# A change to a kernel

A Trainium2 kernel in Tile for eight cores. Each change is traced through the code before it is run; then its result is given, and at the end why.

## The inputs

From the reference program:

~~~python
D_MODEL = 1024
BATCH = 1
SEQ = 512
DEPTH = 2
D_MIX = 2 * D_MODEL
M_HEADS = 4
M_HEAD_DIM = D_MIX // 4 // M_HEADS
M_WIDTH = M_HEADS * M_HEAD_DIM
M_CONV = 4
M_CHUNK = 128
S_WIDTH = D_MIX // 2
S_HEAD_DIM = 64
S_HEADS = S_WIDTH // S_HEAD_DIM
S_GROUPS = 4
S_STATE = 128
S_CONV = 4
S_CHUNK = 128
C_WIDTH = D_MIX - M_WIDTH - S_WIDTH
C_KERNEL = 31
D_FF = ((8 * D_MODEL // 3 + 255) // 256) * 256
RMS_EPS = 1e-6
LN_EPS = 1e-5
M_INIT_LOG = -1e30
IN_SIZES = (M_WIDTH, M_WIDTH, M_WIDTH, M_WIDTH, M_HEADS, M_HEADS,
            S_WIDTH, S_WIDTH + 2 * S_GROUPS * S_STATE, S_HEADS, 2 * C_WIDTH)
D_IN_PROJ = sum(IN_SIZES)
kernel_name = "hybrid_mlstm_ssd_convmodule_macaron"
_first_inputs = setup_float32
_narrow_inputs = setup_float32
~~~

The reference program's inputs, by name, type and shape, before any split over the cores:

~~~text
x: bfloat16 [1, 512, 1024]
ffn1_norm: bfloat16 [2, 1024]
ffn1_w_gate: bfloat16 [2, 1024, 2816]
ffn1_w_up: bfloat16 [2, 1024, 2816]
ffn1_w_down: bfloat16 [2, 2816, 1024]
mix_norm: bfloat16 [2, 1024]
w_in: bfloat16 [2, 1024, 6168]
w_out: bfloat16 [2, 2048, 1024]
mlstm_conv_w: bfloat16 [2, 4, 1024]
mlstm_conv_b: bfloat16 [2, 1024]
mlstm_gate_b: bfloat16 [2, 8]
mlstm_norm: bfloat16 [2, 512]
ssd_conv_w: bfloat16 [2, 4, 2048]
ssd_conv_b: bfloat16 [2, 2048]
ssd_dt_bias: bfloat16 [2, 16]
ssd_a_log: bfloat16 [2, 16]
ssd_d: bfloat16 [2, 16]
ssd_norm: bfloat16 [2, 1024]
cm_conv_w: bfloat16 [2, 31, 512]
cm_conv_b: bfloat16 [2, 512]
cm_ln_g: bfloat16 [2, 512]
cm_ln_b: bfloat16 [2, 512]
ffn2_norm: bfloat16 [2, 1024]
ffn2_w_gate: bfloat16 [2, 1024, 2816]
ffn2_w_up: bfloat16 [2, 1024, 2816]
ffn2_w_down: bfloat16 [2, 2816, 1024]
final_norm: bfloat16 [1024]
~~~

## The kernel

This version passes the check below. Parts that the changes do not touch are left out, as marked.

~~~python
import concourse.bass as bass
from concourse import mybir
from concourse.kernels.custom_comms import mesh
F32 = mybir.dt.float32
BF = mybir.dt.bfloat16
I32 = mybir.dt.int32
AF = mybir.ActivationFunctionType
ALU = mybir.AluOpType
AX = mybir.AxisListType
GROUPS = [list(range(8))]
D, FF, DEPTH, HT, TOK = 1024, 2816, 2, 256, 32
FS = FF // 8
KD = D // 128
LEAD = (10.0, 10.0, 10.0, 10.0, 10.0, 10.0, 10.0)
HOT = 20.0
FILL = 0.6
RS = False
MANUAL = {getattr(mybir.EngineType, n) for n in ("PE", "SP", "DVE", "Activation", "Pool")}
def input_shard_spec():
    a = ("core_a", "core_b", "hbm")
    col = (None, None, a)
    row = (None, a, None)
    dim1 = (None, a)
    return {
        "ssd_norm": dim1, "mlstm_norm": dim1, "cm_ln_g": dim1, "cm_ln_b": dim1, "cm_conv_b": dim1,
        "cm_conv_w": col, "ssd_dt_bias": dim1, "ssd_a_log": dim1, "ssd_d": dim1,
        "ffn1_w_gate": col, "ffn1_w_up": col, "ffn1_w_down": row,
        "ffn2_w_gate": col, "ffn2_w_up": col, "ffn2_w_down": row,
    }
class View:
    def __init__(self, root, key, chain=()):
        self.root, self.key, self.chain = root, key, chain
    def _v(self, m, *a, **k):
        return View(self.root, self.key, self.chain + ((m, a, k),))
    def __getitem__(self, i):
        return self._v("__getitem__", i)
    def rearrange(self, *a, **k):
        return self._v("rearrange", *a, **k)
    def unsqueeze(self, *a):
        return self._v("unsqueeze", *a)
    def to_broadcast(self, *a):
        return self._v("to_broadcast", *a)
    def bitcast(self, *a):
        return self._v("bitcast", *a)
    def dyn(self, fn):
        return self._v("__getitem__", fn)
    def part(self, k):
        return View(self.root, (self.key, k), self.chain)
    def get(self):
        x = self.root.real()
        for m, a, k in self.chain:
            x = x[a[0]() if callable(a[0]) else a[0]] if m == "__getitem__" else getattr(x, m)(*a, **k)
        return x
class Tile(View):
    def __init__(self, pool, shape, dtype, name, tag, bufs, handle=None):
        super().__init__(self, self)
        self.make = (pool, shape, dtype, name, tag, bufs)
        self.handle, self.tag, self.bufs = handle, tag, bufs
        self.pre = False
        self.slot = None if handle is not None else (id(pool), tag)
    def real(self):
        if self.handle is None:
            pool, shape, dtype, name, tag, bufs = self.make
            self.handle = pool.tile(shape, dtype, name=name, tag=tag, bufs=bufs)
        return self.handle
class Psum(Tile):
    banks = None
    def bank(self):
        return self.places[self.index % self.bufs][0]
    def __init__(self, places, shape, dtype, tag):
        super().__init__(None, shape, dtype, tag, tag, len(places))
        self.places, self.slot = places, tag
        self.banks = Psum.banks
    def real(self):
        _, shape, dtype, *_ = self.make
        n = 1
        for d in shape[1:]:
            n *= d
        bank, off = self.places[self.index % self.bufs]
        bank = self.banks[bank]
        words = n if dtype == F32 else n // 2
        x = bank[:, off:off + words]
        if dtype != F32:
            x = x.bitcast(dtype)
        if len(shape) > 2:
            names = "abcd"[:len(shape) - 1]
            x = x.rearrange(f"p ({' '.join(names)}) -> p {' '.join(names)}", **{c: d for c, d in zip(names, shape[1:])})
        return x
class Op:
    __slots__ = ("eng", "cost", "run", "reads", "writes", "dma", "h", "preds", "succs", "level", "start", "end", "left", "stream", "banks", "stage", "hot",
                 "pull")
    def __init__(self, eng, cost, run, reads, writes, dma, h):
        self.eng, self.cost, self.run, self.reads, self.writes, self.dma, self.h = eng, cost, run, reads, writes, dma, h
        self.stage, self.hot = Program.stage, Program.hot
LAT = {"V": 0.12, "A": 0.14, "T": 0.22, "G": 0.0, "S": 0.0}
class Program:
    stage, hot = 0, 0
    def __init__(self):
        self.ops, self.h, self.group = [], 0, None
    def add(self, eng, cost, run, reads, writes, dma=None):
        self.cut()
        op = Op(eng, cost, run, reads, writes, dma, self.h)
        self.ops.append(op)
        return op
    def cut(self):
        g, self.group = self.group, None
        if g:
            calls = g[4]
            def run():
                for f, a, k in calls:
                    f()(*[x.get() if isinstance(x, View) else x for x in a],
                        **{n: x.get() if isinstance(x, View) else x for n, x in k.items()})
            self.ops.append(Op("T", g[1], run, g[2], [g[0]], None, self.h))
    def mm(self, f, a, k, cost, also=()):
        out = a[0].key
        if self.group and self.group[0] is not out:
            self.cut()
        if not self.group:
            self.group = [out, 0.0, [], None, []]
        g = self.group
        g[1] += cost
        for x in list(a[1:]) + list(also):
            if x.key not in g[2]:
                g[2].append(x.key)
        g[4].append((f, a, k))
    def call(self, eng, f, a, k, cost):
        out = k.get("out", a[0] if a else None)
        writes = [out.key] + ([k["accum_out"].key] if "accum_out" in k else [])
        reads = [x.key for x in list(a[1:]) + [v for n, v in k.items() if n not in ("out", "accum_out")] if isinstance(x, View)]
        def run():
            f()(*[x.get() if isinstance(x, View) else x for x in a],
                **{n: x.get() if isinstance(x, View) else x for n, x in k.items()})
        return self.add(eng, cost, run, reads, writes)
    def order(self, bias):
# ... lines 135 to 181 left out
        dma, ticks, fill, landed = 7.6, {}, [], {}
        def tensor(t, cols):
            while cols > 1e-6:
                n = int((t + 8.7) // 3.4133)
                rate = 1200.0 if ticks.get(n - 1, 0) < 3060 else 2400.0 if ticks.get(n - 2, 0) < 3060 else 1950.0
                c = min(cols, max(((n + 1) * 3.4133 - 8.7 - t) * rate, 0.01))
                ticks[n] = ticks.get(n, 0) + c
                t, cols = t + c / rate, cols - c
            return t
# ... lines 191 to 194 left out
        while ready:
# ... lines 196 to 252 left out
            if o.dma is not None:
# ... lines 254 to 258 left out
                if o.eng == "G":
                    landed[o.stream] = o.end
            for x in first.get(o, ()):
                owners.setdefault(x.slot, []).append(x)
                if isinstance(x, Psum):
                    live[x.bank()] += 1
            for x in {base(k) for k in list(o.reads) + list(o.writes)}:
                remaining[x] -= 1
                tend[x] = max(tend.get(x, 0.0), o.end)
                if isinstance(x, Psum) and not remaining[x]:
                    live[x.bank()] -= 1
            out.append(o)
            for p in o.succs:
                p.left -= 1
                if not p.left:
                    ready.append(p)
        assert len(out) == len(ops)
        self.makespan = max(o.end for o in out)
        return sorted(fill + out, key=lambda o: o.start)
def bias(o):
    return LEAD[o.stage] * (o.h == 0) + HOT * o.hot
class Engine:
    def __init__(self, k, eng, name):
        self.k, self.eng, self.name = k, eng, name
    def __getattr__(self, m):
        f = lambda: getattr(getattr(self.k.nc, self.name), m)
        if self.eng == "T":
            return lambda *a, n=256, also=(), **k: self.k.prog.mm(f, a, k, 0.02 if n < 48 else n * 0.131 / 256, also)
        return lambda *a, c=0.1, **k: self.k.prog.call(self.eng, f, a, k, c)
class Kernel:
    def __init__(self, tc, ins, outs):
        self.tc, self.nc, self.ins, self.out = tc, tc.nc, ins, outs[0]
    def run(self):
        tc = self.tc
        with (
            tc.sbuf_pool(name="wts", bufs=1) as self.wp,
            tc.sbuf_pool(name="cst", bufs=1) as self.cp,
            tc.sbuf_pool(name="ex", bufs=1) as self.xp,
            tc.sbuf_pool(name="act", bufs=2) as self.sp,
            tc.psum_pool(name="ps", bufs=1) as self.ps,
        ):
            self.body()
    def t(self, shape, dt, name, tag=None, bufs=1, pool=None):
        return Tile(pool or self.sp, shape, dt, name, tag or name, bufs)
    def mm_ps(self, shape=None, dt=F32):
        h = self.prog.h & 1
        return Psum([(2 * h + i, 0) for i in range(2)], shape or [128, 512], dt, f"mm{h}")
    def sm_ps(self, shape, dt=F32):
        h = self.prog.h & 1
        return Psum([(4 + 2 * h, 0), (5 + 2 * h, 0), (4 + 2 * h, 256)], shape, dt, f"sm{h}")
    def xs_ps(self, n):
        h = self.prog.h & 1
        return Psum([(5 + 2 * h, 256 + 32 * i) for i in range(4)], [128, n], F32, f"xs{h}")
    def xp_ps(self):
        return Psum([(7, 384 + 64 * i) for i in range(2)], [128, 80], BF, "xp")
    def fixed(self, shape, dt, name, avail=0.0):
        x = Tile(None, None, None, None, None, 1, self.cp.tile(shape, dt, name=name))
        x.avail = avail
        return x
    def constants(self):
        nc, cp = self.nc, self.cp
        g = nc.gpsimd
        ones = cp.tile([128, 128], F32, name="ones")
        g.memset(ones[:], 1.0)
        self.identf = cp.tile([128, 128], F32, name="identf")
        g.affine_select(out=self.identf[:], in_=ones[:], compare_op=ALU.is_equal, fill=0.0, base=0,
                        pattern=[[-1, 128]], channel_multiplier=1)
        self.identb = cp.tile([128, 128], BF, name="identb")
        nc.vector.tensor_copy(self.identb[:], self.identf[:])
        self.ident2 = cp.tile([128, 64], BF, name="ident2")
        nc.vector.tensor_add(self.ident2[:], self.identf[:, 0:64], self.identf[:, 64:128])
        self.triu = cp.tile([128, 128], F32, name="triu")
        g.affine_select(out=self.triu[:], in_=ones[:], compare_op=ALU.is_ge, fill=0.0, base=0,
                        pattern=[[1, 128]], channel_multiplier=-1)
        self.onesf = ones
        zero = cp.tile([128, 128], F32, name="zero")
        g.memset(zero[:], 0.0)
        self.mpos = cp.tile([128, 128], F32, name="mpos")
        g.affine_select(out=self.mpos[:], in_=zero[:], compare_op=ALU.is_ge, fill=1e30, base=0,
                        pattern=[[1, 128]], channel_multiplier=-1)
        self.mneg = cp.tile([128, 128], F32, name="mneg")
        g.affine_select(out=self.mneg[:], in_=zero[:], compare_op=ALU.is_ge, fill=-1e30, base=0,
                        pattern=[[1, 128]], channel_multiplier=-1)
        self.low = cp.tile([128, 256], F32, name="low")
        g.memset(self.low[:], -1e30)
        self.onesD = cp.tile([128, 128], BF, name="onesD")
        g.memset(self.onesD[:], 1.0 / D)
        self.onesb = cp.tile([128, 256], BF, name="onesb")
        g.memset(self.onesb[:], 1.0)
        self.epsr = cp.tile([1, 128], F32, name="epsr")
        g.memset(self.epsr[:], 1e-6)
        self.lnscale = cp.tile([128, 1], F32, name="lnscale")
        g.memset(self.lnscale[:], -0.5 * 4.852030263919617)
        self.vh = nc.vector.partition_id() // 2
        for n in ("identf", "identb", "ident2", "triu", "onesf", "mpos", "mneg", "low", "onesD", "onesb", "epsr", "lnscale"):
            setattr(self, n, Tile(None, None, None, None, None, 1, getattr(self, n)))
    def dma(self, out, in_, cost, gate, hold, **k):
        nc = self.nc
        def run():
            if hold:
                nc.sync.dma_start(out=self.gt[:], in_=gate.get())
            nc.sync.dma_start(out=out.get(), in_=in_(), **k)
        self.prog.add("S", 0.4, run, [gate.key], [out.key], cost)
    def load_ffn(self, l, w, early=None):
        ins = self.ins
        t, q = {}, []
        for n in ("gate", "up"):
            t[n] = Tile(self.wp, [128, KD, FS], BF, f"w{w}{n}", f"w{w}{n}", 1)
            src = ins[f"ffn{w}_w_{n}"][l].rearrange("(k p) f -> p k f", p=128)
            for k in range(0, KD, 4):
                q.append((t[n][:, k:k + 4, :], lambda src=src, k=k: src[:, k:k + 4, :], 1.07, {}))
        t["down"] = Tile(self.wp, [128, 3, D], BF, f"w{w}down", f"w{w}down", 1)
        dn = ins[f"ffn{w}_w_down"][l]
        q.append((t["down"][:, 0:2, :], lambda: dn[0:256, :].rearrange("(k p) c -> p k c", p=128), 1.6, {}))
        q.append((t["down"][0:96, 2, :], lambda: dn[256:352, :], 0.6, {}))
        return t, q
    def load_mix(self, l):
# ... lines 376 to 380 left out
        wt = Tile(self.wp, [128, KD, 260], BF, f"wt{l}", f"wt{l}", 1)
        for dst, o, off, n in (
            (wt, 192, 1024 + pid * 64, 64), (wt, 0, 1536 + pid * 64, 64), (wt, 64, 2056 + pid * 128, 128),
            (wt, 256, 2048 + hd, 1), (wt, 257, 2052 + hd, 1), (wt, 258, 5128 + pid * 2, 2),
# ... lines 385 to 400 left out
    def load_norms(self):
        nc, ins = self.nc, self.ins
        r = self.cp.tile([56, 128], BF, name="nrows")
        for o, n in ((0, "ffn1_norm"), (16, "mix_norm"), (32, "ffn2_norm")):
            nc.scalar.dma_start(out=r[o:o + 16, :], in_=ins[n].rearrange("l (k p) -> (l k) p", p=128))
        nc.scalar.dma_start(out=r[48:56, :], in_=ins["final_norm"].rearrange("(k p) -> k p", p=128))
        return r
    def load_rows(self):
        nc, cp, ins = self.nc, self.cp, self.ins
        pid, hd = self.pid, self.hd
        def d(out, in_, **k):
            key = self.rw[[n for n, x in tiles.items() if x is out[0]][0]].key
            dst = out[1]
            self.prog.add("S", 0.42, lambda: nc.sync.dma_start(out=dst, in_=in_, **k), [], [key], 0.03)
        r = cp.tile([12, 5, 128], BF, name="rows")
        rc = cp.tile([32, 128], BF, name="rowc")
        nc.vector.memset(r[:], 0.0)
        nc.vector.memset(rc[:], 0.0)
        b = cp.tile([128, 2, 6], BF, name="pb")
        dd = cp.tile([128, 2], BF, name="dd")
        cb = cp.tile([1, 2, 64], BF, name="cb")
# ... lines 422 to 430 left out
        one = lambda a: a.rearrange("p g h c -> p g (h c)")
# ... lines 432 to 453 left out
    def prep_norms(self, r):
        pt = self.xp_ps()[:, 0:56]
        self.T.transpose(pt[:], r[:], self.identb[0:56, 0:56], n=32)
        self.gains = self.fixed([128, 56], F32, "gains")
        self.V.tensor_scalar(self.gains[:], pt[:], 0.375, None, ALU.mult)
    def prep(self):
        rw, V, A, T = self.rw, self.V, self.A, self.T
# ... lines 461 to 482 left out
    def prep_layer(self, l):
        rw, V, A, p = self.rw, self.V, self.A, self.pp[l]
        cols, cc = p["half"][0].root, self.ccol
        for j in range(5):
            for t in range(5):
                c = 4 * l + t if t < 4 else 8 + l
                A.activation(p["dg"][j][:, t, :], self.identb[:], AF.Copy, scale=cols[:, j, c:c + 1], c=0.29)
        for i in range(4):
            V.tensor_mul(p["cd"][:, 4 * i:4 * i + 4, :], self.ident2[:].unsqueeze(1).to_broadcast([128, 4, 64]),
                         cc[:, 16 * l + 4 * i:16 * l + 4 * i + 4].unsqueeze(2).to_broadcast([128, 4, 64]), c=0.33)
        V.tensor_mul(p["dD"][:], self.identb[:], rw["dd"][:, l:l + 1].to_broadcast([128, 128]), c=0.2)
    def rsqrt(self, v, y, n, w):
        V = self.V
        V.tensor_scalar(y.bitcast(I32), v.bitcast(I32), -0.5, 1597463007.0, ALU.mult, ALU.add)
        t = self.t([128, w], F32, f"nrt{n}", bufs=2)[:]
        V.tensor_mul(t, y, y)
        V.tensor_mul(t, t, v)
        V.scalar_tensor_tensor(t, t, -10.0 / 3, t, ALU.add, ALU.mult)
        V.scalar_tensor_tensor(y, t, 5.0, y, ALU.add, ALU.mult)
    def collective(self, kind, out, src, stream, dma):
        def run():
            if kind == "rs":
                mesh.tile_mesh_einops_device(self.tc, out.get(), src.get(), reduce="R p S f -> S p f", op=ALU.add,
                                             replica_groups=GROUPS, stream=stream)
            elif kind == "a2a":
                mesh.tile_mesh_alltoall_device(self.tc, out.get(), src.get(), replica_groups=GROUPS, stream=stream)
            else:
                mesh.tile_mesh_allgather_device(self.tc, out.get(), src.get(), "R P F -> S P R F", replica_groups=GROUPS,
                                                stream=stream)
        op = self.prog.add("G", 0.05, run, [src.key], [out.key], dma)
        op.stream, op.pull = stream, kind == "rs"
    def rms(self, h, sq):
        st = self.xs_ps(TOK)
        for k in range(KD):
            self.T.matmul(st[:], self.onesD[:], sq[:, k, :], start=k == 0, stop=False, n=32)
        self.T.matmul(st[:], self.epsr[:], self.onesf[0:1, 0:TOK], start=False, stop=True, n=32)
        y = self.t([128, TOK], F32, f"ny{h}", bufs=2)
        self.rsqrt(st[:], y[:], f"n{h}", TOK)
        return y
    def square(self, h, xf):
        sq = self.t([128, KD, TOK], BF, f"sq{h}")
        self.A.activation(sq[:], xf[:], AF.Square, c=0.31)
        return sq
    def normed(self, h, xf, g):
        sq = self.square(h, xf)
        self.sq = sq
        xg = self.t([128, KD, TOK], F32, f"xg{h}")
        self.V.tensor_mul(xg[:], xf[:], g.unsqueeze(2).to_broadcast([128, KD, TOK]), c=0.34)
        y = self.rms(h, sq)
        xn = self.t([128, KD, TOK], BF, f"xn{h}")
        self.V.tensor_mul(xn[:], xg[:], y[:].unsqueeze(1).to_broadcast([128, KD, TOK]), c=0.34)
        return xn
    def share(self, h, xf, g):
        xn = self.normed(h, xf, g)
        t = self.t([128, 8, KD * TOK], BF, f"xnT{h}", pool=self.xp)
        self.collective("ag", t[:], xn[:].rearrange("p k t -> p (k t)"), f"s{h}", 1.46)
        self.release(t[0:1, 0, 0:16], self.next(5))
        return t[:].rearrange("p r (k t) -> p r k t", k=KD)
    def release(self, src, q):
        for i, (dst, s, cost, k) in enumerate(q):
            self.dma(dst, s, cost, src, i == 0, **k)
    def exchange(self, h, send):
        if RS:
            rv = self.t([128, KD * TOK], BF, f"rv{h}", pool=self.xp)
            self.collective("rs", rv[:], send[:], f"s{h}", 2.91)
        else:
            rv = self.t([128, 8, KD * TOK], BF, f"rv{h}", pool=self.xp)
            self.collective("a2a", rv[:], send[:], f"s{h}", 1.46)
        return rv
    def reduce(self, h, rv, xf):
        ps = rv
        if not RS:
            ps = self.mm_ps([128, KD * TOK])
            for r in range(8):
                self.T.matmul(ps[:], self.identb[:], rv[:, r, :], start=r == 0, stop=r == 7)
        xo = self.t([128, KD, TOK], F32, f"xres{h}", bufs=2)
        self.V.tensor_add(xo[:].rearrange("p k t -> p (k t)"), ps[:], xf[:].rearrange("p k t -> p (k t)"), c=0.34)
        return xo
    def new_send(self, h):
        return self.t([128, 8, KD * TOK], BF, f"send{h}", pool=self.xp)
    def last_send(self, send, m, ps, scale):
        o = send[:].rearrange("p s (k t) -> p k s t", k=KD)[:, m]
        i = ps[:, 0:HT].rearrange("p (s t) -> p s t", s=8)
        if m == KD - 2:
            self.A.activation(o, i, AF.Copy, scale=scale, c=0.26)
        else:
            self.V.tensor_scalar(o, i, scale, None, ALU.mult, c=0.34)
    def put_send(self, send, m, ps, scale, eng):
        o = send[:].rearrange("p s (k t) -> p k s t", k=KD)[:, m:m + 2]
        i = ps[:].rearrange("p (k s t) -> p k s t", k=2, s=8)
        if eng == 0:
            self.A.activation(o, i, AF.Copy, scale=scale, c=0.48)
        else:
            self.V.tensor_scalar(o, i, scale, None, ALU.mult, c=0.6)
    def ffn(self, h, xT, w):
        V, A, T = self.V, self.A, self.T
        hid = [self.t([128, HT], BF, f"hid{h}{m}") for m in range(3)]
        for m in range(3):
            M = 128 if m < 2 else 96
            if m < 2:
                ps = self.mm_ps()
                gu = [ps[:, 0:HT], ps[:, HT:2 * HT]]
            else:
                gu = [self.mm_ps([128, HT])[:], self.mm_ps([128, HT])[:]]
            th = self.t([128, HT], F32, f"fth{h}", tag=f"yu_{h}")
            gs = self.t([128, HT], F32, f"fgs{h}", tag=f"tu_{h}")
            for j, n in enumerate(("gate", "up")):
                o = gu[j][0:M].rearrange("p (r t) -> p r t", r=8)
                for k in range(KD):
                    T.matmul(o, w[n][:, k, m * 128:m * 128 + M], xT[:, :, k, :], start=k == 0, stop=k == KD - 1)
                self.prog.cut()
            A.activation(th[0:M], gu[0][0:M], AF.Tanh, scale=0.5, c=0.26)
            V.scalar_tensor_tensor(gs[0:M], th[0:M], 1.0, gu[0][0:M], ALU.add, ALU.mult, c=0.34)
            V.tensor_mul(hid[m][0:M], gs[0:M], gu[1][0:M], c=0.34)
        send = self.new_send(h)
        for m in list(range(0, KD - 2, 2)) + [KD - 2, KD - 1]:
            ps = self.mm_ps()
            n = 2 if m < KD - 2 else 1
            for j in range(n):
                for k in range(3):
                    K = 128 if k < 2 else 96
                    T.matmul(ps[:, j * HT:(j + 1) * HT], w["down"][0:K, k, (m + j) * 128:(m + j + 1) * 128],
                             hid[k][0:K], start=k == 0, stop=k == 2)
            if n == 2:
                self.put_send(send, m, ps, 0.25, int(m == 2))
            else:
                self.last_send(send, m, ps, 0.25)
        return self.exchange(h, send)
    def plan(self, l, h):
        if l == 0 and h == 0:
            self.wts[0, 2], a = self.load_ffn(0, 2)
            self.wts[1, 1], b = self.load_ffn(1, 1)
            return a, b, []
        if l == 0:
            self.wts[1, 0], q = self.load_mix(1)
            self.rest = list(self.rest) + q
            return [], [], self.next(5)
        if h == 0:
            self.wts[1, 2], a = self.load_ffn(1, 2)
            return [], a, []
        return [], [], []
    def next(self, n):
        q, self.rest = self.rest[:n], self.rest[n:]
        return q
    def mixer(self, l, h, xT, w, S):
        V, A, T = self.V, self.A, self.T
        base = h * HT
        sm = lambda n, s: self.t([128, *s], F32, f"{n}_{h}")
        G = self.t([128, 2, 4], F32, f"G_{h}")
        th = self.t([128, 2, 192], F32, f"toz_{h}")
# ... lines 633 to 636 left out
        loads = self.plan(l, h)
# ... lines 638 to 663 left out
        R = sm("R", [2, 3])
# ... lines 665 to 671 left out
        def proj(g):
            ps = self.mm_ps()
            for j in range(2):
                m = 2 * g + j
                o = ps[:, j * HT:(j + 1) * HT].rearrange("p (r t) -> p r t", r=8)
                for k in range(KD):
                    T.matmul(o, w["wf"][m][:, k, :], xT[:, :, k, :], start=k == 0, stop=k == KD - 1)
                self.prog.cut()
            n = 2 if g < 2 else 1
            if g == 2:
                tb = self.t([128, HT], F32, f"tb_{h}", tag=f"tu_{h}")
                A.activation(tb[0:64], ps[64:128, HT:2 * HT], AF.Tanh, scale=0.5, c=0.26)
                V.scalar_tensor_tensor(us.part(h)[0:64, 30 + base:30 + base + HT], tb[0:64], 1.0, ps[0:64, HT:2 * HT],
                                       ALU.add, ALU.mult, c=0.34)
            A.copy(xin.part((g, h))[:, 2 * g:2 * g + n, 3 + base:3 + base + HT],
                   ps[:, 0:n * HT].rearrange("p (j t) -> p j t", j=n), c=0.05 + 0.215 * n)
            if g == 2:
                A.copy(us.part(h)[64:128, 29 + base:29 + base + HT], us.part(h)[0:64, 30 + base:30 + base + HT], c=0.26)
        def conv(g):
            n = 2 if g < 2 else 1
            pv = self.mm_ps()
            for j in range(n):
                m = 2 * g + j
                o = pv[:, j * HT:(j + 1) * HT]
                for t in range(4):
                    T.matmul(o, p["dg"][m][:, t, :], xin.part((g, h))[:, m, base + t:base + t + HT], start=t == 0, stop=False,
                             also=(xin.part((g, 0)),))
                T.matmul(o, p["dg"][m][:, 4, :], self.onesb[:], start=False, stop=True)
                self.prog.cut()
            tq = sm("tq", [512])
            A.activation(tq[:, 0:n * HT], pv[:, 0:n * HT], AF.Tanh, c=0.25 * n)
            V.scalar_tensor_tensor(fo[:, 2 * g:2 * g + n, :].rearrange("p j t -> p (j t)"), tq[:, 0:n * HT], 1.0,
                                   pv[:, 0:n * HT], ALU.add, ALU.mult, c=0.3 * n)
        proj(0)
        proj(1)
        pc = self.xs_ps(9).rearrange("p (c s) -> p c s", c=3)
        T.matmul(pc[:, 0, :], self.triu[:], R[:, 0, :], start=True, stop=True, n=32)
        T.matmul(pc[:, 1, :], self.onesf[:, 0:128], R[:, 0, :], start=True, stop=False, n=32)
        T.matmul(pc[:, 1, :], self.triu[:], R[:, 1, :], start=False, stop=True, n=32)
        if h == 0:
            for c in range(2):
                T.matmul(pc[:, 2, :], self.onesf[:, 0:128], R[:, c, :], start=c == 0, stop=c == 1, n=32)
        Q = sm("Q", [2, 4])
        V.tensor_sub(Q[:, :, 3:4], G[:, :, 0:1], pc[:, 0:2, 0:1])
        V.tensor_copy(Q[:, :, 0:3], pc[:, 0:2, :])
        NQ = sm("NQ", [2, 2])
        V.tensor_scalar(NQ[:], Q[:, :, 1:3], -1.0, None, ALU.mult)
        if h == 0:
            lastc = sm("lastc", [3])
            V.tensor_copy(lastc[:], pc[:, 2, :])
        proj(2)
        prow = lambda j, dst: [T.transpose(dst[:, c * 128:(c + 1) * 128], Q[:, c, j:j + 1].to_broadcast([128, 128]),
                                           self.identf[:], n=300) for c in range(2)]
        pcr = self.sm_ps([128, 256])
        prow(3, pcr[:])
        pcs = [self.sm_ps([128, 256]) for r in range(2)]
        for r in range(2):
            prow(1 + r, pcs[r][:])
        M = sm("M", [256])
        V.tensor_tensor_scan(M[:], pcr[:], self.low[:], S["m"][:] if h else -1e30, ALU.max, ALU.max, c=0.6)
        conv(0)
        wd = sm("wd", [2, 128])
        V.tensor_add(wd[:], M[:].rearrange("p (b t) -> p b t", b=2), self.mpos[:, 0:128].unsqueeze(1).to_broadcast([128, 2, 128]), c=0.34)
        ld = sm("ld", [2, 2, 128])
        for r in range(2):
            V.tensor_add(ld[:, r], pcs[r][:].rearrange("p (b t) -> p b t", b=2),
                         self.mneg[:, 0:128].unsqueeze(1).to_broadcast([128, 2, 128]), c=0.34)
        wT, LT = sm("wT", [384]), sm("LT", [2, 384])
        A.activation(wT[:, 0:128], wd[:, 0, :], AF.Exp, scale=-1.0, bias=Q[:, 0, 3:4], c=0.27)
        A.activation(wT[:, 128:256], M[:, 128:256], AF.Exp, scale=-1.0, bias=Q[:, 0, 3:4], c=0.27)
        A.activation(wT[:, 256:384], wd[:, 1, :], AF.Exp, scale=-1.0, bias=Q[:, 1, 3:4], c=0.27)
        conv(1)
        for r in range(2):
            A.activation(LT[:, r, 128:256], pcs[r][:, 128:256], AF.Exp, bias=NQ[:, 0, r:r + 1], c=0.27)
        for r in range(2):
            A.activation(LT[:, r, 0:128], ld[:, r, 0, :], AF.Exp, bias=NQ[:, 0, r:r + 1], c=0.27)
            A.activation(LT[:, r, 256:384], ld[:, r, 1, :], AF.Exp, bias=NQ[:, 1, r:r + 1], c=0.27)
        pmc = self.xs_ps(2).unsqueeze(2)
        for c in range(2):
            T.matmul(pmc[:, c, :], M[0:1, c * 128:(c + 1) * 128], self.onesf[0:1, 0:1], start=True, stop=True, n=32)
        mt = sm("mt", [2, 1])
        V.tensor_add(mt[:], Q[:, :, 0:1], pmc[:])
        fl = sm("fl", [2, 1])
        A.activation(fl[:], mt[:], AF.Exp, scale=-1.0)
        if h == 0:
            X1 = sm("X1", [2, 3])
            V.tensor_scalar(X1[:, :, 0:1], Q[:, :, 3:4], M[:, 255:256], None, ALU.subtract)
            V.tensor_sub(X1[:, :, 1:3], lastc[:, 1:3].unsqueeze(1).to_broadcast([128, 2, 2]), Q[:, :, 1:3])
            A.activation(X1[:], X1[:], AF.Exp)
            V.tensor_add(S["m"][:], lastc[:, 0:1], M[:, 255:256])
            V.tensor_mul(X1[:, :, 1:3], X1[:, :, 1:3], dt[:])
            V.tensor_scalar(S["ma"][:], S["m"][:], self.lnscale[:], None, ALU.add)
        else:
            at = sm("at", [2, 1])
            A.activation(at[:], pmc[:], AF.Exp, scale=-1.0, bias=S["ma"][:])
            ecs = sm("ecs", [2, 2])
            A.activation(ecs[:], Q[:, :, 1:3], AF.Exp)
        conv(2)
        self.release(fo[0:1, 4, 0:16], loads[2])
        q, k_, xs, B, C = (fo[:, j, :] for j in range(5))
        Z = self.t([128, 2, 256], BF, f"Z_{h}")
        ST = self.t([128, 2, 4], F32, f"ST_{h}")
        junk = self.t([128, 128], BF, f"junk_{h}")
        pu = self.sm_ps([128, 2, 64])
        for c in range(2):
            T.matmul(pu[:, c, :], self.onesb[0:1, 0:128], p["cb"], start=True, stop=False, n=64)
            for j in range(16):
                T.matmul(pu[:, c, :], us.part(h)[:, base + c * 128 + 2 * j:base + c * 128 + 2 * j + 128], p["cd"][:, j, :],
                         start=False, stop=j == 15, n=64, also=(us.part(0),))
        for c in range(2):
            A.activation(Z[:, c, 192:256], pu[:, c, :], AF.Copy, accum_out=ST[:, c, 2:3], c=0.2)
# ... lines 783 to 799 left out
        X = self.t([128, 2, 128], BF, f"X_{h}")
# ... lines 801 to 803 left out
        SW = self.t([128, 384], BF, f"SW_{h}")
        V.scalar_tensor_tensor(SW[:], pS[:, 0:384], 128.0 ** -0.5, wT[:], ALU.mult, ALU.mult, c=0.47)
        MT = self.t([128, 2, 384], BF, f"MT_{h}")
# ... lines 807 to 829 left out
        py = self.sm_ps([128, 2, 128])
        for c in range(2):
            T.matmul(py[:, c, :], xs[:, c * 128:(c + 1) * 128], p["dD"][:], start=True, stop=False, n=128)
            for r in range(2):
                o = py[:, c, r * 64:(r + 1) * 64]
                T.matmul(o, MT[:, r, c * 128:(c + 1) * 128], X[:, 0, r * 64:(r + 1) * 64], start=False, stop=c == 0 and r == 1, n=64)
                if c:
                    T.matmul(o, MT[:, r, 256:384], X[:, 1, r * 64:(r + 1) * 64], start=False, stop=r == 1, n=64)
        num = sm("num", [2, 65])
        if h:
            V.tensor_add(num[:], ti[:], ph[:], c=0.2)
        else:
            V.tensor_copy(num[:], ph[:], c=0.2)
        dn = sm("dn", [2, 1])
        V.scalar_tensor_tensor(dn[:], num[:, :, 64:65], -1.0, num[:, :, 64:65], ALU.mult, ALU.max)
        if h:
# ... lines 846 to 849 left out
        for c in range(2):
            A.activation(junk[:], Z[:, c, 0:128], AF.Square, scale=1.0 / 32, accum_out=ST[:, c, 0:1], c=0.27)
        ot = sm("ot", [2, 64])
        V.scalar_tensor_tensor(ot[:], th[:, :, 0:64], 1.0, dn[:].to_broadcast([128, 2, 64]), ALU.add, ALU.mult, c=0.2)
        V.tensor_mul(Z[:, :, 128:192], num[:, :, 0:64], ot[:], c=0.2)
        for c in range(2):
            A.activation(junk[:, 0:64], Z[:, c, 128:192], AF.Square, scale=512.0 ** -0.5, accum_out=ST[:, c, 1:2], c=0.2)
        SR = self.t([128, 8, 8], F32, f"SR{h}", bufs=2, pool=self.xp)
        self.collective("ag", SR[:], ST[:].rearrange("p c s -> p (c s)"), f"s{h}", 0.1)
        self.release(SR[0:1, 0, 0:8].bitcast(BF), loads[1])
        if h == 0:
            pst = self.sm_ps([128, 256])
            for c in range(2):
                T.matmul(pst[:, 0:65], kw[:, c, :], v1[:, c, :], start=c == 0, stop=c == 1, n=65)
            for c in range(2):
                T.matmul(pst[:, 128:256], Bt[:, c, :], Xd[:, c, :], start=c == 0, stop=c == 1, n=128)
            A.copy(S["C"][:], pst[:, 0:65])
            A.copy(S["hT"][:], pst[:, 128:256], c=0.2)
        s4 = SR[:].rearrange("p r (c s) -> p r c s", c=2)
        vv = sm("vv", [2, 3])
        su = sm("su", [2, 2])
        V.tensor_reduce(su[:], s4[:, :, :, 2:4].rearrange("p r c s -> p c s r"), AX.X, ALU.add)
        pa, pb = (s4.dyn(lambda i=i: (slice(None), bass.ds(self.vh * 2 + i, 1), slice(None), slice(0, 2))).rearrange("p r c s -> p (r c) s")
                  for i in range(2))
        V.scalar_tensor_tensor(vv[:, :, 0:2], pa, 1e-6, pb, ALU.add, ALU.add)
        m2 = sm("m2", [2, 1])
        V.scalar_tensor_tensor(m2[:], su[:, :, 0:1], 1.0 / (512.0 * 512.0), su[:, :, 0:1], ALU.mult, ALU.mult)
        V.scalar_tensor_tensor(vv[:, :, 2:3], su[:, :, 1:2], 1e-5, m2[:], ALU.add, ALU.subtract)
        V.tensor_scalar(m2[:], su[:, :, 0:1], 1.0 / 512, None, ALU.mult)
        rs = sm("rs", [2, 3])
        self.rsqrt(vv[:].rearrange("p c s -> p (c s)"), rs[:].rearrange("p c s -> p (c s)"), f"m{h}", 6)
        Zn = self.t([128, 2, 256], BF, f"Zn_{h}")
        for c in range(2):
            A.activation(Zn[:, c, 0:128], Z[:, c, 0:128], AF.Copy, scale=rs[:, c, 0:1], c=0.27)
            V.tensor_scalar(Zn[:, c, 192:256], Z[:, c, 192:256], m2[:, c, :], rs[:, c, 2:3], ALU.subtract, ALU.mult, c=0.15)
        V.tensor_mul(Zn[:, :, 128:192], Z[:, :, 128:192], rs[:, :, 1:2].to_broadcast([128, 2, 64]), c=0.2)
# ... lines 886 to 899 left out
        send = self.new_send(h)
# ... lines 901 to 912 left out
    def mix_state(self):
        V = self.nc.vector
        S = dict(xin=self.fixed([128, 5, 3 + 512 + 1], BF, "cin"), us=self.fixed([128, 30 + 512 + 2], BF, "us"),
                 C=self.fixed([128, 65], BF, "C"), hT=self.fixed([128, 128], BF, "hT"),
                 m=self.fixed([128, 1], F32, "m"), ma=self.fixed([128, 1], F32, "ma"))
        V.memset(S["xin"].real()[:, :, 0:3], 0.0)
        us = S["us"].real()
        V.memset(us[:, 0:30], 0.0)
        V.memset(us[64:128, 285:286], 0.0)
        V.memset(us[64:128, 541:542], 0.0)
        return S
    def finish(self, h, xf, g):
        xn = self.normed(h, xf, g)
        pt = self.sm_ps([128, 2, 128], BF)
        for k in range(KD):
            self.T.transpose(pt[(k // 2) * 32:(k // 2) * 32 + 32, k % 2, :], xn[:, k, :], self.identb[:], n=128)
        fin = self.t([128, 256], BF, f"fin{h}", tag=f"sq{h}")
        self.V.tensor_copy(fin[:], pt[:].rearrange("p a b -> p (a b)"), c=0.34)
        fr = self.t([128, 8, 256], BF, f"fr{h}", tag=f"send{h}", pool=self.xp)
        self.collective("ag", fr[:], fin[:], f"s{h}", 1.46)
        def run():
            for q in range(4):
                dst = self.out[0, h * HT:(h + 1) * HT, q * 256:(q + 1) * 256].rearrange("(r t) f -> t r f", t=32)
                self.nc.sync.dma_start(out=dst, in_=fr[q * 32:(q + 1) * 32, :, :].get())
        self.prog.add("S", 1.6, run, [fr.key], [], 1.5)
    rest = ()
    def record(self):
        pg = self.prog
        S = self.mix_state() if self.nc else None
        ptx = self.sm_ps([128, KD, 64], BF)
        for k in range(KD):
            self.T.transpose(ptx[:, k, :], self.xin[:, k * 128:(k + 1) * 128], self.identb[0:64, 0:64], n=128)
        self.prep_norms(self.nr)
        gain = lambda o: self.gains[:, o:o + 8]
        xf, xT, rv = [None, None], [None, None], [None, None]
        for h in range(2):
            pg.h = h
            xf[h] = self.t([128, KD, TOK], F32, f"xres{h}", bufs=2)
            self.V.tensor_copy(xf[h][:], ptx[:, :, h * 32:h * 32 + 32], c=0.33)
            xT[h] = self.share(h, xf[h], gain(0))
            if h == 0:
                self.later(xT[0])
        for l in range(DEPTH):
            for st in (1, 0, 2):
                pg.cut()
                Program.stage += 1
                if st == 0:
                    pg.h = 2 + l
                    if l == 0:
                        self.prep()
                    self.prep_layer(l)
                for h in range(2):
                    pg.h = h
                    if st:
                        rv[h] = self.ffn(h, xT[h], self.wts[l, st])
                    else:
                        rv[h] = self.mixer(l, h, xT[h], self.wts[l, 0], S)
                for h in range(2):
                    pg.h = h
                    pg.cut()
                    Program.hot = 1
                    xf[h] = self.reduce(h, rv[h], xf[h])
                    if st == 2 and l:
                        self.finish(h, xf[h], gain(48))
                        continue
                    xT[h] = self.share(h, xf[h], gain(16 + 8 * l if st == 1 else 32 + 8 * l if st == 0 else 8))
                    pg.cut()
                    Program.hot = 0
    def later(self, first):
        self.load_rows()
        n = len(self.queue) - 9
        self.release(first[0:1, 0, 0, 0:16], self.q1[4:] + self.queue[:n])
        self.rest = self.queue[n:]
    def filler(self, n, b):
        for _ in range(n):
            self.nc.tensor.matmul(self.bank[b][:, 0:128], self.onesb[:, 0:128].get(), self.onesb[:, 0:128].get(),
                                  start=True, stop=True)
    def warm(self, n):
        ps = self.mm_ps()
        for _ in range(n):
            self.T.matmul(ps[:, 0:256], self.onesb[:, 0:128], self.onesb[:], also=(self.sq,))
    def body(self):
        nc = self.nc
        self.prog = Program()
        Program.stage = Program.hot = 0
        self.prog.filler = self.filler
        self.V, self.A, self.T = Engine(self, "V", "vector"), Engine(self, "A", "scalar"), Engine(self, "T", "tensor")
        self.pid = nc.sync.partition_id()
        self.hd = self.pid // 2
        self.xin = self.fixed([64, D], BF, "x0", 4.0)
        self.gt = self.cp.tile([1, 16], BF, name="gt")
        self.nr = Tile(None, None, None, None, None, 1, self.load_norms())
        for h in range(2):
            nc.sync.dma_start(out=self.xin.real()[h * 32:h * 32 + 32, :],
                              in_=self.ins["x"][0, bass.ds(self.pid * 32 + h * HT, 32), :])
        self.wts = {}
        self.wts[0, 1], self.q1 = self.load_ffn(0, 1)
        for dst, src, _, k in self.q1[:4]:
            nc.sync.dma_start(out=dst.get(), in_=src(), **k)
        self.wts[0, 0], self.queue = self.load_mix(0)
        self.rw = {}
        for w in self.wts[0, 1].values():
            w.pre, w.avail = True, 8.0
        for w in (*self.wts[0, 0]["wf"], self.wts[0, 0]["wt"], self.wts[0, 0]["wo"]):
            w.pre = True
        self.wts[0, 1]["down"].avail = 0.0
        self.constants()
        Psum.banks = self.bank = [self.ps.tile([128, 512], F32, name=f"bank{i}") for i in range(8)]
        self.record()
        with self.tc.manual_schedule(engines=MANUAL):
            for o in self.prog.order(bias):
                o.run()
def kernel(tc, ins, outs):
    Kernel(tc, ins, outs).run()
~~~

## The check

Each version is built for the chip and then run in the instruction-level simulator with its race detector on. The run must end, and the outputs must be finite and agree with the reference within bounds. A version can fail by a data race, a semaphore race, a deadlock, NaN or inf, wrong values, a read of memory that it has not written, or a refusal by the build. The simulator fills memory that was never written with NaN and refuses most reads of bytes that still belong to an earlier tile. Tile gives a tile its slot at its first write; tiles of one tag take their slots in the order in which the code first writes them, while other ready work may be reordered; a deadlock over slots is found when the kernel is built.

## Change 1, to the kernel above

~~~diff
--- before.py
+++ after.py
@@ -14,7 +14,7 @@
 LEAD = (10.0, 10.0, 10.0, 10.0, 10.0, 10.0, 10.0)
 HOT = 20.0
 FILL = 0.6
-RS = False
+RS = ((0, 1, 1), (1, 1, 1))
 MANUAL = {getattr(mybir.EngineType, n) for n in ("PE", "SP", "DVE", "Activation", "Pool")}
 def input_shard_spec():
     a = ("core_a", "core_b", "hbm")
@@ -283,7 +283,7 @@
     def __getattr__(self, m):
         f = lambda: getattr(getattr(self.k.nc, self.name), m)
         if self.eng == "T":
-            return lambda *a, n=256, also=(), **k: self.k.prog.mm(f, a, k, 0.02 if n < 48 else n * 0.131 / 256, also)
+            return lambda *a, n=256, also=(), **k: self.k.prog.mm(f, a, k, 0.035 if n < 48 else n * 0.131 / 256, also)
         return lambda *a, c=0.1, **k: self.k.prog.call(self.eng, f, a, k, c)
 class Kernel:
     def __init__(self, tc, ins, outs):
@@ -330,7 +330,6 @@
         self.triu = cp.tile([128, 128], F32, name="triu")
         g.affine_select(out=self.triu[:], in_=ones[:], compare_op=ALU.is_ge, fill=0.0, base=0,
                         pattern=[[1, 128]], channel_multiplier=-1)
-        self.onesf = ones
         zero = cp.tile([128, 128], F32, name="zero")
         g.memset(zero[:], 0.0)
         self.mpos = cp.tile([128, 128], F32, name="mpos")
@@ -345,18 +344,21 @@
         g.memset(self.onesD[:], 1.0 / D)
         self.onesb = cp.tile([128, 256], BF, name="onesb")
         g.memset(self.onesb[:], 1.0)
-        self.epsr = cp.tile([1, 128], F32, name="epsr")
-        g.memset(self.epsr[:], 1e-6)
+        self.epsr = cp.tile([1, 256], BF, name="epsr")
+        g.memset(self.epsr[:, 0:128], 9.98377799987793e-07)
+        g.memset(self.epsr[:, 128:256], 1.622200012206986e-09)
+        self.triub = cp.tile([128, 128], BF, name="triub")
+        nc.vector.tensor_copy(self.triub[:], self.triu[:])
         self.lnscale = cp.tile([128, 1], F32, name="lnscale")
         g.memset(self.lnscale[:], -0.5 * 4.852030263919617)
         self.vh = nc.vector.partition_id() // 2
-        for n in ("identf", "identb", "ident2", "triu", "onesf", "mpos", "mneg", "low", "onesD", "onesb", "epsr", "lnscale"):
+        for n in ("identf", "identb", "ident2", "triub", "mpos", "mneg", "low", "onesD", "onesb", "epsr", "lnscale"):
             setattr(self, n, Tile(None, None, None, None, None, 1, getattr(self, n)))
     def dma(self, out, in_, cost, gate, hold, **k):
         nc = self.nc
         def run():
             if hold:
-                nc.sync.dma_start(out=self.gt[:], in_=gate.get())
+                nc.sync.dma_start(out=(self.gt if hold == 1 else self.gtf)[:], in_=gate.get())
             nc.sync.dma_start(out=out.get(), in_=in_(), **k)
         self.prog.add("S", 0.4, run, [gate.key], [out.key], cost)
     def load_ffn(self, l, w, early=None):
@@ -515,7 +517,8 @@
         st = self.xs_ps(TOK)
         for k in range(KD):
             self.T.matmul(st[:], self.onesD[:], sq[:, k, :], start=k == 0, stop=False, n=32)
-        self.T.matmul(st[:], self.epsr[:], self.onesf[0:1, 0:TOK], start=False, stop=True, n=32)
+        for i in range(2):
+            self.T.matmul(st[:], self.epsr[:, i * 128:i * 128 + 128], self.onesb[0:1, 0:TOK], start=False, stop=i == 1, n=32)
         y = self.t([128, TOK], F32, f"ny{h}", bufs=2)
         self.rsqrt(st[:], y[:], f"n{h}", TOK)
         return y
@@ -538,20 +541,20 @@
         self.collective("ag", t[:], xn[:].rearrange("p k t -> p (k t)"), f"s{h}", 1.46)
         self.release(t[0:1, 0, 0:16], self.next(5))
         return t[:].rearrange("p r (k t) -> p r k t", k=KD)
-    def release(self, src, q):
+    def release(self, src, q, dt=BF):
         for i, (dst, s, cost, k) in enumerate(q):
-            self.dma(dst, s, cost, src, i == 0, **k)
-    def exchange(self, h, send):
-        if RS:
-            rv = self.t([128, KD * TOK], BF, f"rv{h}", pool=self.xp)
+            self.dma(dst, s, cost, src, (i == 0) * (1 + (dt == F32)), **k)
+    def exchange(self, h, send, rs=False):
+        if rs:
+            rv = self.t([128, KD * TOK], BF, f"rs{h}", pool=self.xp)
             self.collective("rs", rv[:], send[:], f"s{h}", 2.91)
         else:
             rv = self.t([128, 8, KD * TOK], BF, f"rv{h}", pool=self.xp)
             self.collective("a2a", rv[:], send[:], f"s{h}", 1.46)
         return rv
-    def reduce(self, h, rv, xf):
+    def reduce(self, h, rv, xf, rs=False):
         ps = rv
-        if not RS:
+        if not rs:
             ps = self.mm_ps([128, KD * TOK])
             for r in range(8):
                 self.T.matmul(ps[:], self.identb[:], rv[:, r, :], start=r == 0, stop=r == 7)
@@ -574,7 +577,7 @@
             self.A.activation(o, i, AF.Copy, scale=scale, c=0.48)
         else:
             self.V.tensor_scalar(o, i, scale, None, ALU.mult, c=0.6)
-    def ffn(self, h, xT, w):
+    def ffn(self, h, xT, w, rs=False):
         V, A, T = self.V, self.A, self.T
         hid = [self.t([128, HT], BF, f"hid{h}{m}") for m in range(3)]
         for m in range(3):
@@ -607,7 +610,7 @@
                 self.put_send(send, m, ps, 0.25, int(m == 2))
             else:
                 self.last_send(send, m, ps, 0.25)
-        return self.exchange(h, send)
+        return self.exchange(h, send, rs)
     def plan(self, l, h):
         if l == 0 and h == 0:
             self.wts[0, 2], a = self.load_ffn(0, 2)
@@ -704,30 +707,48 @@
                                    pv[:, 0:n * HT], ALU.add, ALU.mult, c=0.3 * n)
         proj(0)
         proj(1)
-        pc = self.xs_ps(9).rearrange("p (c s) -> p c s", c=3)
-        T.matmul(pc[:, 0, :], self.triu[:], R[:, 0, :], start=True, stop=True, n=32)
-        T.matmul(pc[:, 1, :], self.onesf[:, 0:128], R[:, 0, :], start=True, stop=False, n=32)
-        T.matmul(pc[:, 1, :], self.triu[:], R[:, 1, :], start=False, stop=True, n=32)
+        Rb = self.t([128, 2, 6], BF, f"Rb_{h}")
+        V.tensor_copy(Rb[:, :, 0:3], R[:])
+        V.tensor_sub(Rb[:, :, 3:6], R[:], Rb[:, :, 0:3])
+        pc = self.xs_ps(18).rearrange("p (c s) -> p c s", c=3)
+        one = self.onesb[:, 0:128]
+        T.matmul(pc[:, 0, :], self.triub[:], Rb[:, 0, :], start=True, stop=True, n=32)
+        T.matmul(pc[:, 1, :], one, Rb[:, 0, :], start=True, stop=False, n=32)
+        T.matmul(pc[:, 1, :], self.triub[:], Rb[:, 1, :], start=False, stop=True, n=32)
         if h == 0:
             for c in range(2):
-                T.matmul(pc[:, 2, :], self.onesf[:, 0:128], R[:, c, :], start=c == 0, stop=c == 1, n=32)
+                T.matmul(pc[:, 2, :], one, Rb[:, c, :], start=c == 0, stop=c == 1, n=32)
+        cs = sm("cs", [3, 6])
+        n = 3 if h == 0 else 2
+        V.tensor_copy(cs[:, 0:n], pc[:, 0:n])
         Q = sm("Q", [2, 4])
-        V.tensor_sub(Q[:, :, 3:4], G[:, :, 0:1], pc[:, 0:2, 0:1])
-        V.tensor_copy(Q[:, :, 0:3], pc[:, 0:2, :])
+        V.tensor_add(Q[:, :, 0:3], cs[:, 0:2, 0:3], cs[:, 0:2, 3:6])
+        V.tensor_sub(Q[:, :, 3:4], G[:, :, 0:1], Q[:, :, 0:1])
+        qh = self.t([128, 2, 4], BF, f"qh_{h}")
+        V.tensor_copy(qh[:], Q[:])
+        qr = sm("qr", [2, 2])
+        V.tensor_sub(qr[:], Q[:, :, 1:3], qh[:, :, 1:3])
+        qm = self.t([128, 2, 2], BF, f"qm_{h}")
+        V.tensor_copy(qm[:], qr[:])
+        ql = self.t([128, 2, 2], BF, f"ql_{h}")
+        V.tensor_sub(ql[:], qr[:], qm[:])
         NQ = sm("NQ", [2, 2])
         V.tensor_scalar(NQ[:], Q[:, :, 1:3], -1.0, None, ALU.mult)
         if h == 0:
             lastc = sm("lastc", [3])
-            V.tensor_copy(lastc[:], pc[:, 2, :])
+            V.tensor_add(lastc[:], cs[:, 2, 0:3], cs[:, 2, 3:6])
         proj(2)
-        prow = lambda j, dst: [T.transpose(dst[:, c * 128:(c + 1) * 128], Q[:, c, j:j + 1].to_broadcast([128, 128]),
-                                           self.identf[:], n=300) for c in range(2)]
+        def prow(parts, dst):
+            for c in range(2):
+                for i, (x, j) in enumerate(parts):
+                    T.matmul(dst[:, c * 128:(c + 1) * 128], x[:, c, j:j + 1].to_broadcast([128, 128]), self.identb[:],
+                             start=i == 0, stop=i == len(parts) - 1, n=128)
         pcr = self.sm_ps([128, 256])
-        prow(3, pcr[:])
+        prow([(qh, 3)], pcr[:])
         pcs = [self.sm_ps([128, 256]) for r in range(2)]
         for r in range(2):
-            prow(1 + r, pcs[r][:])
-        M = sm("M", [256])
+            prow([(qh, 1 + r), (qm, r), (ql, r)], pcs[r][:])
+        M = self.t([128, 256], BF, f"M_{h}")
         V.tensor_tensor_scan(M[:], pcr[:], self.low[:], S["m"][:] if h else -1e30, ALU.max, ALU.max, c=0.6)
         conv(0)
         wd = sm("wd", [2, 128])
@@ -748,17 +769,19 @@
             A.activation(LT[:, r, 256:384], ld[:, r, 1, :], AF.Exp, bias=NQ[:, 1, r:r + 1], c=0.27)
         pmc = self.xs_ps(2).unsqueeze(2)
         for c in range(2):
-            T.matmul(pmc[:, c, :], M[0:1, c * 128:(c + 1) * 128], self.onesf[0:1, 0:1], start=True, stop=True, n=32)
+            T.matmul(pmc[:, c, :], M[0:1, c * 128:(c + 1) * 128], self.onesb[0:1, 0:1], start=True, stop=True, n=32)
         mt = sm("mt", [2, 1])
         V.tensor_add(mt[:], Q[:, :, 0:1], pmc[:])
         fl = sm("fl", [2, 1])
         A.activation(fl[:], mt[:], AF.Exp, scale=-1.0)
         if h == 0:
             X1 = sm("X1", [2, 3])
-            V.tensor_scalar(X1[:, :, 0:1], Q[:, :, 3:4], M[:, 255:256], None, ALU.subtract)
+            ml = sm("ml", [1])
+            V.tensor_copy(ml[:], M[:, 255:256])
+            V.tensor_scalar(X1[:, :, 0:1], Q[:, :, 3:4], ml[:], None, ALU.subtract)
             V.tensor_sub(X1[:, :, 1:3], lastc[:, 1:3].unsqueeze(1).to_broadcast([128, 2, 2]), Q[:, :, 1:3])
             A.activation(X1[:], X1[:], AF.Exp)
-            V.tensor_add(S["m"][:], lastc[:, 0:1], M[:, 255:256])
+            V.tensor_add(S["m"][:], lastc[:, 0:1], ml[:])
             V.tensor_mul(X1[:, :, 1:3], X1[:, :, 1:3], dt[:])
             V.tensor_scalar(S["ma"][:], S["m"][:], self.lnscale[:], None, ALU.add)
         else:
@@ -856,7 +879,7 @@
             A.activation(junk[:, 0:64], Z[:, c, 128:192], AF.Square, scale=512.0 ** -0.5, accum_out=ST[:, c, 1:2], c=0.2)
         SR = self.t([128, 8, 8], F32, f"SR{h}", bufs=2, pool=self.xp)
         self.collective("ag", SR[:], ST[:].rearrange("p c s -> p (c s)"), f"s{h}", 0.1)
-        self.release(SR[0:1, 0, 0:8].bitcast(BF), loads[1])
+        self.release(SR[0:1, 0, 0:8], loads[1], F32)
         if h == 0:
             pst = self.sm_ps([128, 256])
             for c in range(2):
@@ -964,14 +987,14 @@
                 for h in range(2):
                     pg.h = h
                     if st:
-                        rv[h] = self.ffn(h, xT[h], self.wts[l, st])
+                        rv[h] = self.ffn(h, xT[h], self.wts[l, st], (l, st, h) in RS)
                     else:
                         rv[h] = self.mixer(l, h, xT[h], self.wts[l, 0], S)
                 for h in range(2):
                     pg.h = h
                     pg.cut()
                     Program.hot = 1
-                    xf[h] = self.reduce(h, rv[h], xf[h])
+                    xf[h] = self.reduce(h, rv[h], xf[h], (l, st, h) in RS)
                     if st == 2 and l:
                         self.finish(h, xf[h], gain(48))
                         continue
@@ -1001,6 +1024,7 @@
         self.hd = self.pid // 2
         self.xin = self.fixed([64, D], BF, "x0", 4.0)
         self.gt = self.cp.tile([1, 16], BF, name="gt")
+        self.gtf = self.cp.tile([1, 8], F32, name="gtf")
         self.nr = Tile(None, None, None, None, None, 1, self.load_norms())
         for h in range(2):
             nc.sync.dma_start(out=self.xin.real()[h * 32:h * 32 + 32, :],
~~~

### Trace

**1. Hunks in order.**
- `RS`: from a flag to a tuple of (l, st, h) triples.
- `Engine`: cost of a short matmul goes from 0.02 to 0.035.
- `constants`: the `self.onesf` name goes; `epsr` becomes [1,256] BF, filled by two memsets; new `triub` [128,128] BF; the wrap list drops `triu` and `onesf`.
- `dma`/`release`: `hold` takes 0, 1 or 2 and picks `gt` or the new `gtf` [1,8] F32.
- `rms`: two BF epsilon matmuls.
- `exchange`, `reduce`, `ffn`, `record`: a per-call `rs`; new tag `rs{h}`.
- `mixer`: BF splits `Rb`, `qh`, `qm`, `ql`; `pc` of 18 words; `cs`; `prow` as matmuls; `M` in BF; `ml`; an F32 gate from `SR`.

**2. RS membership.** The triples match the call `(l, st, h) in RS`. Trips: (0,1,0) False, (0,1,1) True, (0,2,1) False, (1,1,1) True, (1,2,1) False. `ffn` and `reduce` evaluate the same expression, so can the branches disagree? No: l, st and h have the same values in both loops. `mixer` calls sit at st 0, and no triple has st 0; the matching reduce there gets False. The mixer's own tail is left out, but `exchange` defaults to `rs=False`.

**3. The rs path.** `rv` is [128,256] BF under tag `rs1`, apart from `rv1` with its [128,8,256], so one tag does not mix two shapes. `send` is [128,8,256], matching "p S f" of `reduce="R p S f -> S p f"`; each core's own S leaves p f, which is [128,256]. `reduce` then sets `ps = rv` and `V.tensor_add` adds [128,256] BF to F32, both in SBUF. Without `rs` it would take an `mm1` slot; the skipped slot is simply not created. `op.stream` stays `s1` and `op.pull` is set as before for "rs". The helper's internals and the part of `order` that uses `pull` are left out; a residual risk stays there, with no fault shown.

**4. Constants.** `triub` is copied from `self.triu[:]`, still a raw pool tile at that point and written by `affine_select` earlier; Tile tracks the cross-engine dependency. The loop later wraps `triub`. Does a printed line still use `self.onesf` or a wrapped `self.triu`? The old uses were in `rms`, `pc`, `pmc`, and each is replaced in this diff. Lines left out of `prep` and `mixer` cannot be judged. 0 and 1 are exact in BF.

**5. Epsilon.** `epsr[:, 0:128]` and `epsr[:, 128:256]` are [1,128], both written. Against `onesb[0:1, 0:32]` K is 1 and the output is [128,32]. The sum is 9.98377800e-07 + 1.6222e-09, which is 1e-6. The flags run: k=0 starts, i=0 neither, i=1 stops. One group on one output, so nothing else clears its bits between: `mm` keeps it as one op. Closed.

**6. Gate DMA.** `(i == 0) * (1 + (dt == F32))` gives 1 for BF, 2 for F32, and 0 for later entries. With 2 the destination is `gtf` [1,8] F32, source `SR[0:1, 0, 0:8]`, also [1,8] F32: no cast. The Trainium skill's DMA page ties casting to the GpSimd queue, so equal dtypes matter on `nc.sync`. The other callers pass BF slices of 16 into `gt` [1,16]. Legal.

**7. Cumulative sums.** `Rb[:, :, 0:3]` gets the high part, then `3:6` the residual; the read and write ranges are disjoint within one tile. `pc` has 3 x 6 = 18 words in a slot of 32 (offsets 256, 288, 320, 352), so no overlap. `Rb[:, 0, :]` has N = 6. In one bank: `pc[0]` starts and stops; `pc[1]` starts, then accumulates `triub` times block 1; `pc[2]` starts and accumulates for h = 0. Does a later start damage an earlier group? The Trainium skill's PSUM page says `first_mm` clears bits over the bank, not data; each earlier group is complete, so its data stands. All share `pc`'s key and therefore one op.

For h = 1, column `pc[:, 2]` is unwritten. `n` is 2 there and `cs[:, 0:2]` alone is copied and read; `lastc` reads `cs[:, 2]` only for h = 0, where n is 3. Closed by `n = 3 if h == 0 else 2`. `proj` and `conv` assign their own `n`, so the outer name does not leak in.

**8. Q and its splits.** `Q[:, :, 0:3]` is high plus low from `cs`; both operands are SBUF, so the one-PSUM-input rule holds. `Q[:, :, 3:4]` reads the just-written column 0. All four columns are written before `V.tensor_copy(qh[:], Q[:])`. `qr` holds the residual of columns 1:3, `qm` its BF, `ql` the rest; indices `(qh, 1 + r), (qm, r), (ql, r)` line up for r = 0 and 1.

**9. prow.** `x[:, c, j:j+1].to_broadcast([128, 128])` as the stationary gives out[m, n] = sum over k of x[k]·I[k, n] = x[n], the same rows as the old transpose. Both operands are BF and the output is F32 PSUM. For three parts: start, middle, stop; then c = 1 starts afresh after c = 0 is complete. Three BF pieces retain nearly all of fp32, so `LT` keeps its precision. `pcr` takes only `qh`, so about 8 bits: does that damage values?

**10. The BF stabiliser.** `M` feeds `wd`, `wT`, `pmc` and `ml`. `wT` uses exp(Q3 − M) with full Q3; `fl` and `at` use `pmc`, which is the same rounded M through an exact 1; `X1` and `S["m"]` use `ml`, a copy of that M. Numerator, floor `fl` and carried state are scaled by one consistent factor, which cancels in the ratio. Rounding only moves exponents by a small relative part of M. Finite for ordinary gates.

The operand pairs: `M[0:1, ...]` BF with `onesb[0:1, 0:1]` BF. The pointer scalar is F32 `ml`. The scan writes BF to SBUF with max, which sums nothing; the Trainium skill does not say that a scan's output must be fp32.

**11. Slots and space.** New mixer tiles have per-half names with one buffer; layer 0's readers precede layer 1's writers in the recorded order. Growth from these mixer tiles is some hundred bytes, against 512 bytes saved per `M`; `triub`, `rs1` and `gtf` come on top. No sum is needed.

**12. Weighing.** No printed line yields a fault. The riskiest new access is the copy out of `pc`, closed by `n = 3 if h == 0 else 2`; behind it stand the reduce-scatter helper and left-out uses of `onesf`, neither shown to fail. The forecast is a pass.

Verdict before the run: it passes the check (chance of passing: 77 in 100).

### Result

The version passed the check.

## Why change 1 passed

A near version produced NaN or inf:

~~~text
concourse.bass_interp.WorkerFailure: Worker process crashed during simulation: 1 (exit code 1), 3 (exit code 1), 4 (exit code 1), 5 (exit code 1), 6 (exit code 1), 7 (exit code 1), 8 (exit code 1)
Worker 1 raised bass_rust.NonfiniteError: SR0_2759 has 1 nan elements, 6.25%
(The other workers' errors are in this exception's `raised`, and on stderr.)
~~~

From that version to this one:

~~~diff
--- before.py
+++ after.py
@@ -359,5 +359,5 @@
         def run():
             if hold:
-                nc.sync.dma_start(out=self.gt[:], in_=gate.get())
+                nc.sync.dma_start(out=(self.gt if hold == 1 else self.gtf)[:], in_=gate.get())
             nc.sync.dma_start(out=out.get(), in_=in_(), **k)
         self.prog.add("S", 0.4, run, [gate.key], [out.key], cost)
@@ -542,7 +542,7 @@
         self.release(t[0:1, 0, 0:16], self.next(5))
         return t[:].rearrange("p r (k t) -> p r k t", k=KD)
-    def release(self, src, q):
+    def release(self, src, q, dt=BF):
         for i, (dst, s, cost, k) in enumerate(q):
-            self.dma(dst, s, cost, src, i == 0, **k)
+            self.dma(dst, s, cost, src, (i == 0) * (1 + (dt == F32)), **k)
     def exchange(self, h, send, rs=False):
         if rs:
@@ -880,5 +880,5 @@
         SR = self.t([128, 8, 8], F32, f"SR{h}", bufs=2, pool=self.xp)
         self.collective("ag", SR[:], ST[:].rearrange("p c s -> p (c s)"), f"s{h}", 0.1)
-        self.release(SR[0:1, 0, 0:8].bitcast(BF), loads[1])
+        self.release(SR[0:1, 0, 0:8], loads[1], F32)
         if h == 0:
             pst = self.sm_ps([128, 256])
@@ -1025,4 +1025,5 @@
         self.xin = self.fixed([64, D], BF, "x0", 4.0)
         self.gt = self.cp.tile([1, 16], BF, name="gt")
+        self.gtf = self.cp.tile([1, 8], F32, name="gtf")
         self.nr = Tile(None, None, None, None, None, 1, self.load_norms())
         for h in range(2):
~~~

The risky access is the gate read of `SR`. The near version reads it as `SR[0:1, 0, 0:8].bitcast(BF)`: 8 F32 words become 16 BF elements, half of which are the low 16 bits of a float. Those bits are arbitrary, and a half whose exponent field is all ones with a nonzero mantissa counts as a BF NaN. The message fits: `SR0_2759` has 1 NaN element at 6.25%, which is 1 of 16. The name also fits, since `plan` returns a non-empty second list only for h = 0.

The passing version reads the same 32 bytes as 8 F32 words into `gtf`, through `self.release(SR[0:1, 0, 0:8], loads[1], F32)` and the choice on `hold`. Its clean run shows that those words are not F32 NaN. Both sides are F32, so the `nc.sync` DMA does not cast; the Trainium skill allows a cast only from GpSimd.

The kernel before change 1 had the bitcast too. Only the bit patterns of its values protected it; likely the new rounding in change 1 moved them, though the values themselves are not printed. The deciding rule, that a DMA source is tested for NaN under the dtype it is viewed as, is not stated in the message; it follows from its 1 in 16 elements and from the pass once only the view and its destination changed. The printed code uses `gt` only as the gate's destination, so the chip would copy harmless bytes; not run.

The trace in hindsight. The forecast was right. Step 6 came nearest: it checked that `gtf` and `SR[0:1, 0, 0:8]` are both F32 [1,8], but justified this by the cast rule and never asked what the old BF view did to the low halves of the floats. Step 12 named the copy out of `pc` as the riskiest access instead. The pass settles step 3's doubt about the reduce-scatter helper and step 4's about left-out uses of `onesf` and `triu`, both of which rested on unprinted lines; it also bears out step 10 on the BF `M` within the check's bounds.

To carry over. When a gate DMA or other dummy read views F32 data through a 16-bit bitcast, check whether the low halves can form NaN under that dtype, above all when a change alters the values' rounding; an earlier pass with the same line may rest on the data alone.
